# A change to a kernel

A Trainium2 kernel in raw Bass. Each change is traced through the code before it is run; then its result is given, and at the end why.

## The inputs

From the reference program:

~~~python
D_MODEL = 1024
BATCH = 1
SEQ = 256
DEPTH = 2
N_MIXERS = 4
F32 = jnp.float32
ROPE_THETA = 10000.0
DEEPNORM_ALPHA = (2.0 * DEPTH) ** 0.25
DEEPNORM_BETA = (8.0 * DEPTH) ** -0.25
LN_EPS = 1e-5
NEG_INF = -1e30
D_FF = ((8 * D_MODEL + 3 * 256 - 1) // (3 * 256)) * 256
RWKV_HEAD_DIM = 64
RWKV_HEADS = D_MODEL // RWKV_HEAD_DIM
RWKV_LORA_DECAY = 64
RWKV_LORA_ICLR = 64
RWKV_LORA_GATE = 128
RWKV_GN_EPS = 64e-5
GDN_HEAD_DIM = 128
GDN_HEADS = D_MODEL // GDN_HEAD_DIM
GDN_CONV = 4
GDN_CHUNK = 64
GDN_QKV = 3 * GDN_HEADS * GDN_HEAD_DIM
GDN_PROJ = 4 * GDN_HEADS * GDN_HEAD_DIM + 2 * GDN_HEADS
DIFF_HEADS = 8
DIFF_HEAD_DIM = D_MODEL // (2 * DIFF_HEADS)
ATTN_Q_BLOCK = 128
SWA_HEAD_DIM = 64
SWA_Q_HEADS = D_MODEL // SWA_HEAD_DIM
SWA_KV_HEADS = SWA_Q_HEADS // 8
SWA_WINDOW = 128
SWA_QKV = (SWA_Q_HEADS + 2 * SWA_KV_HEADS) * SWA_HEAD_DIM
N_META = 16
BLOCK = 128
SSD_HEADS = 8
SSD_HEAD_DIM = 64
SSD_D = SSD_HEADS * SSD_HEAD_DIM
SSD_GROUPS = 2
SSD_STATE = 64
def setup_inputs(seed=0):
    out = dict(first_inputs(seed))
    for name, value in second_inputs(seed + 1).items():
        if name != "x":
            out[name + "_2"] = value
    return out
def setup_inputs(seed=0):
    import zlib
    import numpy as np
    out = dict(_drawn_inputs(seed))
    spreads = {}
    factors = {'rwkv_w1': 8.0,
     'rwkv_w2': 8.0,
     'rwkv_a0': 5.752,
     'rwkv_k_k': 4.178,
     'rwkv_gn_g': 8.0,
     'rwkv_gn_b': 8.0,
     'gdn_norm_g': 8.0,
     'conv_b_2': 6.205,
     'd_skip_2': 8.0,
     'ssd_norm_g_2': 7.804,
     'fox_f_b_2': 27.984,
     'mla_q_norm_g_2': 8.0,
     'mla_kv_norm_g_2': 8.0}
    for name, (base, spread) in spreads.items():
        noise = np.random.default_rng([zlib.crc32(name.encode()), seed]).standard_normal(out[name].shape)
        drawn = base * np.exp(spread * noise) if base else spread * noise
        out[name] = jnp.asarray(drawn.astype(out[name].dtype))
    for name, factor in factors.items():
        out[name] = (out[name] * factor).astype(out[name].dtype)
    return out
~~~

## The kernel

This version passes the check below. Parts that the changes do not touch are left out, as marked.

~~~python
from contextlib import ExitStack
import numpy as np
import concourse.bass as bass
from concourse import mybir
ALU = mybir.AluOpType
ACT = mybir.ActivationFunctionType
F32 = mybir.dt.float32
F32R = mybir.dt.float32r
AX_X = mybir.AxisListType.X
P = 128
D = 1024
DT = D // P
SEQ = 256
META = 16
TALL = META + SEQ
DEPTH = 2
ALPHA = (2.0 * DEPTH) ** 0.25
FF = 2816
FT = FF // P
BLOCKS = 16
RING = 5
HIGHS = 3
SLOTS = 10
EPS_LN = 1e-5
NEG = -1e30
DECAY_SCALE = float(np.exp(-0.5))
BANKS = 8
PIECES = [(0, 1), (0, 0)] + [(0, q) for q in range(2, 6)] + [(1, q) for q in range(6)]
FIRST = 2
PIECE_SLABS = 4
ADA_SLABS = len(PIECES) * PIECE_SLABS
# ... lines 32 to 37 stand in the diff
        while len(m) % BLOCKS:
            m.append(("pad", 0, 0, 0))
    m += _dense("rwkv_k", 0, 8, 8)
    m += _dense("w1a1", 0, 1, 8)
    m += _dense("w2a2", 0, 8, 1)
    m += _dense("rwkv_r", 0, 8, 8)
    m += _dense("rwkv_v", 0, 8, 8)
    m += _dense("g1", 0, 1, 8)
# ... lines 46 to 71 stand in the diff
                m += _dense("ukv", i, 4, 1)
                m += _dense("mix_out", i, 8, 8)
# ... lines 74 to 77 left out
STAGES = ("ffn", "gdn", "ffn", "ffn", "mixer", "ffn", "ffn", "mixer", "ffn")
STAGE_SLABS = {"ffn": FT * 24 // BLOCKS, "gdn": -(-(1 + 32 * 8) // BLOCKS), "mixer": -(-(1 + 21 * 8) // BLOCKS)}
STAGE_AT = [sum(STAGE_SLABS[x] for x in STAGES[:n]) for n in range(len(STAGES) + 1)]
# ... lines 81 to 84 left out
def param_columns():
    cols, at = {}, 0
    def add(name, n):
        nonlocal at
        cols[name] = at
        at += n
# ... lines 91 to 116 left out
def constants():
    parts, cols, at = [], {}, 0
    def add(name, a):
        nonlocal at
        a = np.asarray(a, np.float32)
        full = np.zeros((P, a.shape[1]), np.float32)
        full[: a.shape[0]] = a
        cols[name] = at
        at += a.shape[1]
        parts.append(full)
# ... lines 127 to 139 left out
        add(f"level{l}", lv[l])
    add("hsel", np.concatenate([(np.arange(16)[None, :] == 2 * j + r // 64) for j in range(8)], 1))
# ... lines 142 to 147 stand in the diff
    add("half", np.stack([i < 64, i >= 64], 1))
    add("half_fox", 64.0**-0.5 * np.stack([i < 64, i >= 64], 1))
# ... lines 150 to 159 left out
        self.sent, self.taken, self.last = {}, {}, None
    def sig(self, sem):
        self.sent[sem] = self.sent.get(sem, 0) + 1
        self.last = (sem, self.sent[sem])
        return sem
    def nth(self, sem, n=1):
        self.taken[sem] = self.taken.get(sem, 0) + n
        return self.taken[sem]
def first_and_second_block(nc, stream, ada, params, consts, xin, cin, meta, out):
# ... lines 169 to 173 left out
    nv, na, ng = nc.vector, nc.scalar, nc.gpsimd
    with ExitStack() as ctx:
        def sb(name, shape):
            return ctx.enter_context(nc.sbuf_tensor(name, shape, F32))
        def sem(name):
            return ctx.enter_context(nc.semaphore(name))
# ... lines 180 to 190 left out
        arena = over("arena", [P, SLOTS, DT, TALL], F32, arena_at)
# ... lines 192 to 198 left out
        one = sb("one", [P, 1])
        acc = sb("acc", [P, 2, D])
# ... lines 201 to 203 left out
        small = sb("small", [P, 3, TALL])
        silu_t = sb("silu_t", [P, 2, TALL])
# ... lines 206 to 210 left out
        cols = sb("cols", [P, 64])
# ... lines 212 to 214 left out
        bank = [ctx.enter_context(nc.psum_tensor(f"bank{b}", [P, 512], F32)) for b in range(BANKS)]
        slab_loaded = [sem(f"slab_loaded{s}") for s in range(RING)]
        slab_used = sem("slab_used")
        inputs_loaded, cond_loaded, consts_loaded = sem("inputs_loaded"), sem("cond_loaded"), sem("consts_loaded")
        ada_loaded = [sem(f"ada_loaded{n}") for n in range(HIGHS)]
        ada_used, first_piece, later_piece = sem("ada_used"), sem("first_piece"), sem("later_piece")
        piece_summed, ada_scaled = sem("piece_summed"), sem("ada_scaled")
        stored = sem("stored")
# ... lines 223 to 229 stand in the diff
        full_for_vector, full_for_scalar = full["vector"], full["scalar"]
        free = {r: [sem(f"bank{b}_free_by_{r}") for b in range(BANKS)] for r in ("vector", "scalar")}
        cond_ready = sem("cond_ready")
        gate_full, silu_ready = sem("gate_full"), sem("silu_ready")
# ... lines 234 to 239 stand in the diff
        v2p, a2p = sem("vector_result_for_tensor"), sem("scalar_result_for_tensor")
# ... lines 241 to 246 stand in the diff
            return arena[:, i, j, t0:t0 + T]
        def pc(name, j=0, rows=P, width=1):
            return par[0:rows, PC[name] + j:PC[name] + j + width]
        def cm(name, w=P, off=0, rows=P, r0=0):
            return con[r0:rows, CC[name] + off:CC[name] + off + w]
        ident = cm("ident")
        def input_high(stage, k, T):
            return input_parts[stage][:, k, TALL - T:TALL]
        def input_rest(k, T):
            return input_parts["low"][:, k, TALL - T:TALL]
        def hidden_high(f, T):
            return hidden_parts["high"][:, f, 0:T]
# ... lines 259 to 276 left out
        def xview(T):
            return TALL - T
# ... lines 279 to 316 left out
        def _(eng):
# ... lines 318 to 320 left out
            def freed(b):
                r = prev[b] or "vector"
                n = pe.nth(free[r][b], 1 if prev[b] else 0)
                prev[b] = None
                return free[r][b], n
            def mm(o, l, r, start=True, stop_=True, hold=False):
                ins = nc.tensor.matmul(o, l, r, start=start, stop=stop_, skip_group_check=True)
                if owed and not hold:
                    ins.then_inc(owed.pop(0), 1)
                return ins
# ... lines 331 to 335 left out
            def closing(b, reader):
                prev[b] = reader
                return full[reader][b]
            def told(b, reader):
                return full[reader][b]
# ... lines 341 to 354 left out
            def split_block(key):
                while M[at[0]][0] == "pad":
                    at[0] += 1
                n = at[0]
                assert M[n] == key, (M[n], key)
                s = n // BLOCKS
                q = HL.index(s)
                if n % BLOCKS == 0:
                    by_vector = sum(low_by_vector_engine(x) for x in range(q + 1))
                    if low_by_vector_engine(q):
                        eng.wait_ge(low_by_vector, by_vector)
                    else:
                        eng.wait_ge(low_by_gpsimd, q + 1 - by_vector)
                    left(s)
                at[0] += 1
                return high[:, q % HIGHS, n % BLOCKS, :], ring_low[:, s % RING, n % BLOCKS, :]
            def by_parts(o, w_high, w_low, x_high, x_low, first, last, signal=None):
# ... lines 372 to 374 left out
                if last and signal is not None:
                    m.then_inc(signal, 1)
# ... lines 377 to 382 stand in the diff
                    eng.wait_ge(*freed(b))
                    for k in range(DT):
                        split_product(bank[b][:, 0:T], (name, layer, n0 + n, k), input_high(stage, k, T),
                                      input_rest(k, T), k == 0, k == DT - 1, closing(b, reader))
                    prev[b] = freed_by or reader
            def project(name, layer, n_tiles, k_tiles, rhs, T, banks, reader, n0=0, ready=None, final=False, freed_by=None):
                for n in range(n_tiles):
                    b = banks[n % len(banks)]
                    eng.wait_ge(*freed(b))
                    for k in range(k_tiles):
# ... lines 393 to 396 left out
                        if k == k_tiles - 1:
                            m.then_inc(closing(b, reader), 1)
# ... lines 399 to 402 left out
            def residual(n):
# ... lines 404 to 459 stand in the diff
            def row_sums(src_slot, b, reader, sel, width, wait=None):
# ... lines 461 to 657 left out
            sum_piece(len(PIECES) - 1, 0, later_piece)
            out_projection("rwkv_out", 0, 8, lambda k: tl(5, k), SEQ)
# ... lines 660 to 670 stand in the diff
            for k in range(8):
# ... lines 672 to 678 stand in the diff
            row_sums(8, 4, "vector", "hsel8", 8)
# ... lines 680 to 779 left out
            def by_packed(o, lhs, rhs, hold):
                for i, (s0, sn) in enumerate(QT):
# ... lines 782 to 795 stand in the diff
                eng.wait_ge(*freed(4))
# ... lines 797 to 921 left out
            for l in range(DEPTH):
# ... lines 923 to 929 left out
                norm(T)
        @block.scalar
# ... lines 932 to 944 stand in the diff
                if q >= HIGHS:
                    eng.wait_ge(slab_used, HL[q - HIGHS] + 1)
                act(high[:, q % HIGHS], ring[:, s % RING], ACT.Copy).then_inc(a.sig(high_ready), 1)
            def scaled(a_slab):
                at = a_slab % HIGHS
                eng.wait_ge(ada_loaded[at], 16 * (a_slab // HIGHS + 1))
                for half in range(2):
                    k = 2 * (a_slab % PIECE_SLABS) + half
                    piece = a_slab // PIECE_SLABS
                    to = ada_ring[:, at, half] if k else acc[:, piece % 2]
                    if k == 0:
                        eng.wait_ge(piece_summed, piece - 1)
                    act(to, ada_ring[:, at, half], ACT.Copy, scale=cond[:, k:k + 1]).then_inc(a.sig(ada_scaled), 1)
            def norm_out(n, T, signal=input_high_ready):
                t0 = xview(T)
                for j in range(DT):
                    if j % 2 == 0:
                        eng.wait_ge(normed, a.nth(normed))
                    if n < len(STAGES):
                        act(input_high(STAGES[n], j, T), tl(9, j, T), ACT.Identity, bias=lnc[:, n, 1, j:j + 1],
                            scale=lnc[:, n, 0, j:j + 1]).then_inc(a.sig(signal), 1)
                        continue
                    act(tl(US, j, T, t0), tl(9, j, T), ACT.Identity, bias=lnc[:, n, 1, j:j + 1],
# ... lines 968 to 982 stand in the diff
                    eng.wait_ge(full_for_scalar[b], a.nth(full_for_scalar[b]))
                    act(dst(n), bank[b][:, 0:T], func, **{k: v(n) for k, v in kw.items()}).then_inc(a.sig(last if last and n == n_tiles - 1 else free["scalar"][b]), 1)
            eng.wait_ge(cond_loaded, 16)
            act(cond[:, :], cond[:, :], ACT.Silu).then_inc(a.sig(cond_ready), 1)
            eng.wait_ge(inputs_loaded, 48)
            B4 = [0, 1, 2, 3]
# ... lines 989 to 1041 left out
            act(slot(3)[:, :, 0:SEQ], slot(5)[:, :, 0:SEQ], ACT.Square).then_inc(a.sig(a2p), 1)
            eng.wait_ge(v2a, a.nth(v2a))
            act(small[0:16, 2, 0:SEQ], small[0:16, 2, 0:SEQ], ACT.Sqrt).then_inc(a.sig(a2v), 1)
            eng.wait_ge(ada_used, ADA_SLABS)
# ... lines 1046 to 1068 stand in the diff
                    weights_high(STAGE_AT[1] + HIGHS + n // 2)
            eng.wait_ge(*a.last)
            act(slot(8)[:, :, 0:SEQ], slot(2)[:, :, 0:SEQ], ACT.Square).then_inc(a.sig(astep), 1)
            act(slot(3)[:, :, 0:SEQ], slot(4)[:, :, 0:SEQ], ACT.Square).then_inc(a.sig(a2p), 1)
# ... lines 1073 to 1105 left out
            act(slot(8)[:, :, 0:SEQ], slot(7)[:, :, 0:SEQ], ACT.Square).then_inc(a.sig(a2p), 1)
            eng.wait_ge(v2a, a.nth(v2a))
            act(small[0:8, 2, 0:SEQ], small[0:8, 2, 0:SEQ], ACT.Sqrt).then_inc(a.sig(a2v), 1)
            first_highs(2)
# ... lines 1110 to 1127 stand in the diff
                        weights_high(STAGE_AT[4 + 3 * l] + HIGHS + n // 2)
                for n in range(13):
                    b = n % 4
                    eng.wait_ge(full_for_scalar[b], a.nth(full_for_scalar[b]))
# ... lines 1132 to 1160 left out
                for h in range(8):
                    for i, (s0, sn) in enumerate(QT):
# ... lines 1163 to 1165 left out
                        act(PKT[0:sn, h % 2, PK[i]:PK[i] + T - s0], bank[b][0:sn, o:o + T - s0], ACT.Exp,
                                 bias=cols[0:sn, 24 * i + 12 + h - 0:24 * i + 13 + h] if 0 else decay_col(i, h, sn)).then_inc(a.sig(a2v if i == 2 else astep), 1)
# ... lines 1168 to 1180 left out
                for h in range(8):
                    for i, (q0, qn) in enumerate(QT):
                        b, o = ((2 * (h % 2), 0), (2 * (h % 2), P), (2 * (h % 2) + 1, 0))[i]
                        eng.wait_ge(v2a, a.nth(v2a))
                        act(prob(h)[0:qn, i, 0:q0 + qn], bank[b][0:qn, o:o + q0 + qn], ACT.Exp,
                                 bias=cols[0:qn, 52 + i:53 + i], accum_out=cols[0:qn, 56 + i:57 + i]).then_inc(a.sig(a2v), 1)
                    if h:
                        turned(h - 1)
# ... lines 1189 to 1259 stand in the diff
                        eng.wait_ge(full_for_vector[p], v.nth(full_for_vector[p]))
                        nv.tensor_tensor(ZZ[:, 2 * p:2 * p + 2], bank[p][:, 0:256].rearrange("p (n f) -> p n f", n=2),
                                              over_tiles(cm(f"level{l}"), 2, P), ALU.mult).then_inc(v.sig(v2p), 1)
                    for p in range(2):
                        eng.wait_ge(full_for_vector[2 + p], v.nth(full_for_vector[2 + p]))
                        first = 0 if l < levels - 1 else 1
# ... lines 1266 to 1314 left out
            def lerp(i, s):
                for j in range(DT):
                    nv.scalar_tensor_tensor(out=tl(s, j), in0=tl(9, j), scalar=pc("mu", 8 * i + j),
                                                 in1=tl(US, j, SEQ, META), op0=ALU.mult, op1=ALU.add).then_inc(v.sig(lerp_ready), 1)
            lerp(1, 2)
# ... lines 1320 to 1326 stand in the diff
            lerp(0, 3)
# ... lines 1328 to 1496 left out
            def decay_rows():
                softplus(8, SEQ)
                R = lambda n: arena[0:8, 9, n, 0:SEQ]
                nv.tensor_scalar(R(6), R(7), cols[0:8, 48:49], -1.0, ALU.mult, ALU.mult).then_inc(v.sig(vstep), 1)
                eng.wait_ge(*v.last)
                for c in range(2):
                    cs = slice(P * c, P * c + P)
# ... lines 1504 to 1510 stand in the diff
            eng.wait_ge(full_for_vector[5], v.nth(full_for_vector[5]))
# ... lines 1512 to 1571 left out
                nv.tensor_tensor(cols[0:12, 50:51], pc(f"dtb{l}", rows=12), cm("sign12", 1, 0, 12), ALU.mult).then_inc(v.sig(v2a), 1)
# ... lines 1573 to 1611 left out
                    nv.tensor_scalar(tl(8, 4 + g, T), tl(2, 4, T), cm("half", 1, g), None, ALU.mult).then_inc(v.sig(vstep), 1)
# ... lines 1613 to 1687 left out
        def _(eng):
            g = Counts()
            g.sent[ada_used] = FIRST * PIECE_SLABS
            def rest(out, whole, part, signal):
                ng.tensor_tensor(out, whole, part, ALU.subtract).then_inc(signal, 1)
# ... lines 1693 to 1707 stand in the diff
                        rest(hidden_rest(f, T), tl(6 + f // DT, f % DT, T), hidden_high(f, T).bitcast(F32), hidden_low)
                for q in range(q0 + HIGHS, STAGE_AT[n + 1]):
# ... lines 1710 to 1712 left out
            for n in range(FIRST, len(PIECES)):
                for k in range(DT):
# ... lines 1715 to 1717 left out
                    if k:
                        if k > 1:
                            eng.wait_ge(*g.last)
# ... lines 1721 to 1726 stand in the diff
                    rest(input_parts["low"][:, :, 0:META], arena[:, US, :, 0:META],
                         input_parts["ffn"][:, :, 0:META].bitcast(F32), meta_low)
                stage(n, SEQ if n < 3 else TALL, SEQ if n < 4 else TALL)
def _pack_stream(x):
    def padded(a, rows=P, width=P):
        full = np.zeros((rows, width), np.float32)
# ... lines 1733 to 1767 left out
    for at, (name, layer, n, k) in enumerate(m):
# ... lines 1769 to 1779 left out
    cols = param_columns()
# ... lines 1781 to 1833 left out
~~~

## The check

Each version is built for the chip and then run in the instruction-level simulator with its race detector on. The run must end, and the outputs must be finite and agree with the reference within bounds. A version can fail by a data race, a semaphore race, a deadlock, NaN or inf, wrong values, a read of memory that it has not written, or a refusal by the build. The simulator fills memory that was never written with NaN and refuses most reads of bytes that still belong to an earlier tile.

## Change 1, to the kernel above

~~~diff
--- before.py
+++ after.py
@@ -32,6 +32,10 @@
 PROJ_SLABS = 14
 def _dense(name, layer, n_tiles, k_tiles):
     return [(name, layer, n, k) for n in range(n_tiles) for k in range(k_tiles)]
+def _first_four(tiles, k_tiles):
+    return [(*tile, k) for k in range(k_tiles) for tile in tiles]
+def ffn_first(gate, up, layer, up0):
+    return [(gate, layer, 0), (up, layer, up0), (gate, layer, 1), (up, layer, up0 + 1)]
 def manifest():
     m = []
     def whole_slab():
@@ -46,26 +50,31 @@
     m += _dense("g2", 0, 8, 1)
     m += _dense("rwkv_out", 0, 8, 8)
     whole_slab()
-    for n in range(FT):
+    m += _first_four(ffn_first("ffn_in", "ffn_in", 0, FT), 8)
+    for n in range(2, FT):
         m += [("ffn_in", 0, n, k) for k in range(8)] + [("ffn_in", 0, FT + n, k) for k in range(8)]
     m += _dense("ffn_out", 0, 8, FT)
+    m += _first_four([("gdn_in", 0, n) for n in range(4)], 8)
     m += [("gdn_ba", 0, 0, 0)]
-    m += _dense("gdn_in", 0, 32, 8)
+    m += _dense("gdn_in", 0, 32, 8)[32:]
     whole_slab()
     m += _dense("gdn_out", 0, 8, 8)
     whole_slab()
-    for n in range(FT):
+    m += _first_four(ffn_first("ffn_in", "ffn_in", 1, FT), 8)
+    for n in range(2, FT):
         m += [("ffn_in", 1, n, k) for k in range(8)] + [("ffn_in", 1, FT + n, k) for k in range(8)]
     m += _dense("ffn_out", 1, 8, FT)
     for i in range(DEPTH):
         for f in (1, 2):
             whole_slab()
-            for n in range(FT):
+            m += _first_four(ffn_first(f"gate{f}", f"up{f}", i, 0), 8)
+            for n in range(2, FT):
                 m += [(f"gate{f}", i, n, k) for k in range(8)] + [(f"up{f}", i, n, k) for k in range(8)]
             m += _dense(f"down{f}", i, 8, FT)
             if f == 1:
+                m += _first_four([("mix_in", i, n) for n in range(4)], 8)
                 m += [("dtf", i, 0, 0)]
-                m += _dense("mix_in", i, 19, 8)
+                m += _dense("mix_in", i, 19, 8)[32:]
                 m += _dense("kr", i, 2, 8)
                 whole_slab()
                 m += _dense("uq", i, 4, 2)
@@ -142,6 +151,7 @@
     add("hselT", np.concatenate([(np.arange(16)[:, None] == 2 * j + c // 64) for j in range(8)], 1))
     add("sel12", np.concatenate([np.repeat(np.arange(12)[:, None] == h, P, 1) for h in range(12)], 1))
     add("mean", np.full((P, P), 1.0 / D))
+    add("half_mean", np.full((P, P), 2.0 / D))
     add("sign12", np.where(np.arange(12) < 8, 1.0, -1.0)[:, None])
     add("hsel8", np.concatenate([np.repeat(np.arange(8)[None, :] == j, P, 0) for j in range(8)], 1))
     add("reset64", np.broadcast_to((np.arange(SEQ) % 64 != 0)[None, :], (P, SEQ)))
@@ -223,7 +233,7 @@
         high_ready = sem("weights_high_ready")
         low_by_gpsimd, low_by_vector = sem("weights_low_by_gpsimd"), sem("weights_low_by_vector")
         hidden_low = sem("hidden_low")
-        input_low, input_whole, meta_low, a2g = sem("input_low"), sem("input_whole"), sem("meta_low"), sem("meta_high")
+        input_low, meta_low, a2g = sem("input_low"), sem("meta_low"), sem("meta_high")
         output_ready = sem("output_ready")
         vstep, astep, pool_step = sem("vector_step"), sem("scalar_step"), sem("pool_step")
         full = {r: [sem(f"bank{b}_full_for_{r}") for b in range(BANKS)] for r in ("vector", "scalar")}
@@ -234,6 +244,8 @@
         up_full, hidden_ready = sem("up_full"), sem("hidden_ready")
         resid_ready = sem("resid_ready")
         centered, squared = sem("centered"), sem("squared")
+        square_added, base_ready, sums_ready = sem("square_added"), sem("residual_base_ready"), sem("base_sums_ready")
+        shift_ready, shift_squared = sem("shift_ready"), sem("shift_squared")
         var_ready, std_ready = sem("var_ready"), sem("std_ready")
         normed, input_high_ready = sem("normed"), sem("input_high_ready")
         lerp_ready, lerp_used = sem("lerp_ready"), sem("lerp_used")
@@ -241,6 +253,10 @@
         v2a, a2v = sem("vector_result_for_scalar"), sem("scalar_result_for_vector")
         p2v = sem("tensor_done_for_vector")
         XAS, US = 0, 1
+        def x_sums(half, T):
+            return acc[:, 0, TALL * half:TALL * half + T]
+        def square_sums(T):
+            return acc[:, 1, 0:T]
         def slot(i):
             return arena[:, i]
         def tl(i, j, T=SEQ, t0=0):
@@ -377,6 +393,21 @@
             def split_product(o, key, x_high, x_low, first, last, signal=None):
                 w_high, w_low = split_block(key)
                 by_parts(o, w_high, w_low, x_high, x_low, first, last, signal)
+            def first_four(stage, tiles, T, signals):
+                for b in range(4):
+                    eng.wait_ge(*freed(b))
+                for k in range(DT):
+                    eng.wait_ge(input_high_ready, pe.nth(input_high_ready))
+                    blocks = [split_block((*tile, k)) for tile in tiles]
+                    x_high, x_low = input_high(stage, k, T), input_rest(k, T)
+                    for b, (w_high, w_low) in enumerate(blocks):
+                        mm(bank[b][:, 0:T], w_high, x_high, k == 0, False)
+                        mm(bank[b][:, 0:T], w_low, x_high, False, False)
+                    eng.wait_ge(input_low, pe.nth(input_low))
+                    for b, (w_high, w_low) in enumerate(blocks):
+                        m = mm(bank[b][:, 0:T], w_high, x_low, False, k == DT - 1, hold=k == DT - 1)
+                        if k == DT - 1:
+                            m.then_inc(signals[b], 1)
             def project_by_parts(stage, name, layer, n_tiles, T, banks, reader, n0=0, freed_by=None):
                 for n in range(n_tiles):
                     b = banks[n % len(banks)]
@@ -404,56 +435,67 @@
                 while resid["got"] < n:
                     eng.wait_ge(resid_ready, pe.nth(resid_ready))
                     resid["got"] += 1
+            def shift(T):
+                for b in (1, 2, 3):
+                    eng.wait_ge(*freed(b))
+                mm(bank[3][:, 0:T], cm("half_mean"), x_sums(0, T), True, True, hold=True).then_inc(told(3, "vector"), 1)
+            def early_mean(T):
+                residual(7)
+                eng.wait_ge(*freed(4))
+                mm(bank[4][:, 0:T], cm("mean"), x_sums(0, T), True, False)
+                mm(bank[4][:, 0:T], cm("mean"), x_sums(1, T), False, False)
             def out_projection(name, layer, k_tiles, rhs, T, n0=0):
                 resid["got"] = 0
                 for n in range(DT):
                     b = 6 + n % 2
                     eng.wait_ge(*freed(b))
                     residual(n - 1)
+                    if n == 5:
+                        shift(T)
                     for k in range(k_tiles):
+                        if n == 7 and k == 5:
+                            early_mean(T)
                         m = mm(bank[b][:, 0:T], w((name, layer, n, k)), rhs(k), k == 0, k == k_tiles - 1,
                                hold=k == k_tiles - 1)
                         if k == k_tiles - 1:
                             m.then_inc(full["vector"][b], 1)
             def norm(T):
                 t0 = xview(T)
-                eng.wait_ge(*freed(4))
-                for j in range(DT):
-                    residual(j + 1)
-                    m = mm(bank[4][:, 0:T], cm("mean"), tl(XAS, j, T, t0), j == 0, j == DT - 1, hold=j == DT - 1)
-                    if j == DT - 1:
-                        m.then_inc(told(4, "vector"), 1)
                 eng.wait_ge(*freed(5))
-                for j in range(DT):
-                    if j % 2 == 0:
-                        eng.wait_ge(squared, pe.nth(squared))
-                    m = mm(bank[5][:, 0:T], cm("mean"), tl(9, j, T), j == 0, j == DT - 1, hold=j == DT - 1)
-                    if j == DT - 1:
-                        m.then_inc(told(5, "vector"), 1)
+                eng.wait_ge(square_added, pe.nth(square_added, 6))
+                mm(bank[5][:, 0:T], cm("mean"), square_sums(T), True, False)
+                residual(8)
+                mm(bank[4][:, 0:T], cm("mean"), tl(XAS, 7, T, t0), False, True, hold=True).then_inc(told(4, "vector"), 1)
+                eng.wait_ge(squared, pe.nth(squared, 8))
+                mm(bank[5][:, 0:T], cm("mean"), tl(9, 7, T), False, True, hold=True).then_inc(told(5, "vector"), 1)
             def ffn(name_g, name_u, name_d, layer, T, up0):
-                for b in range(4):
-                    eng.wait_ge(*freed(b))
-                for f in range(FT):
-                    if f >= 2:
+                first_four("ffn", ffn_first(name_g, name_u, layer, up0), T, (gate_full, up_full, gate_full, up_full))
+                for f in range(2, FT):
+                    if f >= 3:
                         eng.wait_ge(hidden_ready, pe.nth(hidden_ready))
-                    g, u = 2 * (f % 2), 2 * (f % 2) + 1
+                    else:
+                        eng.wait_ge(*freed(4))
+                        eng.wait_ge(*freed(5))
+                    g, u = 2 * (f % 3), 2 * (f % 3) + 1
                     for k in range(DT):
-                        if f == 0:
-                            eng.wait_ge(input_low, pe.nth(input_low))
                         split_product(bank[g][:, 0:T], (name_g, layer, f, k), input_high("ffn", k, T), input_rest(k, T),
                                       k == 0, k == 7, gate_full)
                     for k in range(DT):
                         split_product(bank[u][:, 0:T], (name_u, layer, up0 + f, k), input_high("ffn", k, T),
                                       input_rest(k, T), k == 0, k == 7, up_full)
-                pe.nth(hidden_ready, 2)
+                pe.nth(hidden_ready, 3)
                 resid["got"] = 0
                 for n in range(DT):
                     b = 6 + n % 2
                     eng.wait_ge(*freed(b))
                     residual(n - 1)
+                    if n == 5:
+                        shift(T)
                     for k in range(FT):
                         if n == 0:
                             eng.wait_ge(hidden_low, pe.nth(hidden_low))
+                        if n == 7 and k == 10:
+                            early_mean(T)
                         split_product(bank[b][:, 0:T], (name_d, layer, n, k), hidden_high(k, T),
                                       hidden_rest(k, T), k == 0, k == FT - 1, full["vector"][b])
                 left(at[0] // BLOCKS)
@@ -660,11 +702,12 @@
             norm(SEQ)
             ffn("ffn_in", "ffn_in", "ffn_out", 0, SEQ, FT)
             norm(SEQ)
+            first_four("gdn", [("gdn_in", 0, n) for n in range(4)], SEQ, [closing(b, "vector") for b in B4])
+            prev[0:4] = ["scalar"] * 4
             eng.wait_ge(*freed(4))
             eng.wait_ge(*freed(5))
             w_high, w_low = split_block(("gdn_ba", 0, 0, 0))
             for k in range(8):
-                eng.wait_ge(input_low, pe.nth(input_low))
                 c = slice(16 * k, 16 * k + 8)
                 by_parts(bank[4][0:8, 0:SEQ], w_high[:, c], w_low[:, c], input_high("gdn", k, SEQ),
                          input_rest(k, SEQ), k == 0, k == 7, told(4, "scalar"))
@@ -672,7 +715,7 @@
                 c = slice(16 * k + 8, 16 * k + 16)
                 by_parts(bank[5][0:8, 0:SEQ], w_high[:, c], w_low[:, c], input_high("gdn", k, SEQ),
                          input_rest(k, SEQ), k == 0, k == 7, told(5, "scalar"))
-            project_by_parts("gdn", "gdn_in", 0, 24, SEQ, B4, "vector", freed_by="scalar")
+            project_by_parts("gdn", "gdn_in", 0, 20, SEQ, B4, "vector", n0=4, freed_by="scalar")
             project_by_parts("gdn", "gdn_in", 0, 8, SEQ, B4, "scalar", n0=24)
             left(-(-at[0] // BLOCKS))
             eng.wait_ge(a2p, pe.nth(a2p))
@@ -782,14 +825,15 @@
                     m = mm(o[:, s0:T], lhs(i, sn), rhs[0:sn, PK[i]:PK[i] + T - s0], i == 0, i == 2, hold=hold and i == 2)
                 return m
             def mixer(l):
+                first_four("mixer", [("mix_in", l, n) for n in range(4)], T, [closing(b, "vector") for b in B4])
+                prev[0:4] = ["scalar"] * 4
                 eng.wait_ge(*freed(4))
                 w_high, w_low = split_block(("dtf", l, 0, 0))
                 for k in range(8):
-                    eng.wait_ge(input_low, pe.nth(input_low))
                     c = slice(12 * k, 12 * k + 12)
                     by_parts(bank[4][0:12, 0:T], w_high[:, c], w_low[:, c], input_high("mixer", k, T),
                              input_rest(k, T), k == 0, k == 7, told(4, "scalar"))
-                project_by_parts("mixer", "mix_in", l, 6, T, B4, "vector", freed_by="scalar")
+                project_by_parts("mixer", "mix_in", l, 2, T, B4, "vector", n0=4, freed_by="scalar")
                 project_by_parts("mixer", "mix_in", l, 13, T, B4, "scalar", n0=6)
                 project_by_parts("mixer", "kr", l, 1, T, [6], "vector")
                 eng.wait_ge(a2p, pe.nth(a2p))
@@ -932,13 +976,23 @@
         def _(eng):
             a = Counts()
             act = na.activation
-            def norm(T, last=False):
-                t0 = xview(T)
-                for q in range(4):
+            def norm(T, highs=()):
+                act(cols[0:1, 61:62], one[0:1, :], ACT.Sqrt).then_inc(a.sig(astep), 1)
+                for j in range(7):
                     eng.wait_ge(centered, a.nth(centered))
-                    act(arena[:, 9, 2 * q:2 * q + 2, 0:T], arena[:, XAS, 2 * q:2 * q + 2, t0:t0 + T], ACT.Square).then_inc(a.sig(squared), 1)
+                    if j >= 3:
+                        eng.wait_ge(square_added, a.nth(square_added))
+                    to = bank[1 + j % 2][:, 0:T] if j else square_sums(T)
+                    act(to, tl(9, j, T), ACT.Square).then_inc(a.sig(squared), 1)
+                    if j >= 5 and highs:
+                        weights_high(highs[j - 5])
+                a.nth(square_added, 2)
+                eng.wait_ge(centered, a.nth(centered))
+                act(tl(9, 7, T), tl(9, 7, T), ACT.Square).then_inc(a.sig(squared), 1)
+                eng.wait_ge(shift_ready, a.nth(shift_ready))
+                act(small[:, 0, 0:T], small[:, 0, 0:T], ACT.Square).then_inc(a.sig(shift_squared), 1)
                 eng.wait_ge(var_ready, a.nth(var_ready))
-                act(small[:, 1, 0:T], small[:, 0, 0:T], ACT.Sqrt).then_inc(a.sig(std_ready), 1)
+                act(small[:, 1, 0:T], small[:, 1, 0:T], ACT.Sqrt).then_inc(a.sig(std_ready), 1)
             def weights_high(q):
                 s = HL[q]
                 eng.wait_ge(slab_loaded[s % RING], 16 * (s // RING + 1))
@@ -968,15 +1022,22 @@
                              scale=lnc[:, n, 0, j:j + 1]).then_inc(a.sig(signal), 1)
             def ffn(n, T):
                 q0 = STAGE_AT[n]
+                weights_high(q0 + 2)
+                weights_high(q0 + 3)
                 for f in range(FT):
                     eng.wait_ge(gate_full, a.nth(gate_full))
-                    act(silu_t[:, f % 2, 0:T], bank[2 * (f % 2)][:, 0:T], ACT.Silu).then_inc(a.sig(silu_ready), 1)
-                    weights_high(q0 + HIGHS + f)
-                for q in range(q0 + HIGHS + FT, STAGE_AT[n + 1]):
+                    if f >= 2:
+                        eng.wait_ge(hidden_ready, a.nth(hidden_ready))
+                    act(silu_t[:, f % 2, 0:T], bank[2 * (f % 3)][:, 0:T], ACT.Silu).then_inc(a.sig(silu_ready), 1)
+                    weights_high(q0 + 4 + f)
+                a.nth(hidden_ready, 2)
+                for q in range(q0 + 4 + FT, STAGE_AT[n + 1]):
                     weights_high(q)
             def first_highs(n):
-                for q in range(HIGHS):
+                for q in range(2):
                     weights_high(STAGE_AT[n] + q)
+            def next_highs(n):
+                return (STAGE_AT[n], STAGE_AT[n] + 1)
             def copies(n_tiles, banks, dst, func=ACT.Copy, T=SEQ, last=None, **kw):
                 for n in range(n_tiles):
                     b = banks[n % len(banks)]
@@ -1046,23 +1107,24 @@
             first_highs(0)
             norm(SEQ), norm_out(0, SEQ)
             ffn(0, SEQ)
-            first_highs(1)
-            norm(SEQ), norm_out(1, SEQ)
+            norm(SEQ, next_highs(1)), norm_out(1, SEQ)
+            weights_high(STAGE_AT[1] + 2)
             rows8 = lambda n, T=SEQ, r=8: arena[0:r, 9, n, 0:T]
-            eng.wait_ge(full_for_scalar[4], a.nth(full_for_scalar[4]))
             eng.wait_ge(v2a, a.nth(v2a))
-            act(rows8(0), bank[4][0:8, 0:SEQ], ACT.Sigmoid).then_inc(a.sig(astep), 1)
-            eng.wait_ge(full_for_scalar[5], a.nth(full_for_scalar[5]))
-            act(rows8(1), bank[5][0:8, 0:SEQ], ACT.Identity, bias=pc("gdn_dtb", rows=8)).then_inc(a.sig(astep), 1)
-            eng.wait_ge(*a.last)
             def soft(r, T, alog):
                 act(rows8(2, T, r), rows8(1, T, r), ACT.Abs).then_inc(a.sig(astep), 1)
                 eng.wait_ge(*a.last)
                 act(cols[0:r, 48:49], pc(alog, rows=r), ACT.Exp).then_inc(a.sig(astep), 1)
                 act(rows8(2, T, r), rows8(2, T, r), ACT.Exp, scale=-1.0).then_inc(a.sig(a2v), 1)
-            soft(8, SEQ, "gdn_alog")
             for n in range(24):
                 b = n % 4
+                if n == 3:
+                    eng.wait_ge(full_for_scalar[4], a.nth(full_for_scalar[4]))
+                    act(rows8(0), bank[4][0:8, 0:SEQ], ACT.Sigmoid).then_inc(a.sig(astep), 1)
+                    eng.wait_ge(full_for_scalar[5], a.nth(full_for_scalar[5]))
+                    act(rows8(1), bank[5][0:8, 0:SEQ], ACT.Identity, bias=pc("gdn_dtb", rows=8)).then_inc(a.sig(astep), 1)
+                    eng.wait_ge(*a.last)
+                    soft(8, SEQ, "gdn_alog")
                 eng.wait_ge(v2a, a.nth(v2a))
                 act(tl((2, 4, 5)[n // 8], n % 8), XX[:, b].rearrange("p a f -> p (a f)"), ACT.Silu).then_inc(a.sig(free["scalar"][b]), 1)
                 if n % 2 == 0:
@@ -1110,18 +1172,19 @@
             norm(SEQ), norm_out(2, SEQ)
             ffn(2, SEQ)
             act(input_parts["ffn"][:, :, 0:META], arena[:, US, :, 0:META], ACT.Copy).then_inc(a.sig(a2g), 1)
-            first_highs(3)
-            norm(SEQ), norm_out(3, SEQ)
+            norm(SEQ, next_highs(3)), norm_out(3, SEQ)
             T = TALL
             QT = ((0, 128), (128, 128), (256, 16))
             def mixer(l):
-                eng.wait_ge(full_for_scalar[4], a.nth(full_for_scalar[4]))
+                weights_high(STAGE_AT[4 + 3 * l] + 2)
                 eng.wait_ge(v2a, a.nth(v2a))
-                act(rows8(1, T, 12), bank[4][0:12, 0:T], ACT.Identity, bias=cols[0:12, 50:51], scale=cm("sign12", 1, 0, 12)).then_inc(a.sig(astep), 1)
-                eng.wait_ge(*a.last)
-                soft(12, T, f"alog{l}")
                 for n in range(6):
                     b = n % 4
+                    if n == 3:
+                        eng.wait_ge(full_for_scalar[4], a.nth(full_for_scalar[4]))
+                        act(rows8(1, T, 12), bank[4][0:12, 0:T], ACT.Identity, bias=cols[0:12, 50:51], scale=cm("sign12", 1, 0, 12)).then_inc(a.sig(astep), 1)
+                        eng.wait_ge(*a.last)
+                        soft(12, T, f"alog{l}")
                     eng.wait_ge(v2a, a.nth(v2a))
                     act(tl(2, n, T), tl(3, 4 + b, T), ACT.Silu, bias=pc(f"conv_b{l}", n)).then_inc(a.sig(free["scalar"][b]), 1)
                     if n % 2 == 0:
@@ -1189,71 +1252,126 @@
                 turned(7)
             for l in range(DEPTH):
                 ffn(3 + 3 * l, T)
-                first_highs(4 + 3 * l)
-                norm(T), norm_out(4 + 3 * l, T)
+                norm(T, next_highs(4 + 3 * l)), norm_out(4 + 3 * l, T)
                 mixer(l)
                 first_highs(5 + 3 * l)
                 norm(T), norm_out(5 + 3 * l, T)
                 ffn(5 + 3 * l, T)
-                if l < DEPTH - 1:
-                    first_highs(6 + 3 * l)
-                norm(T)
+                norm(T, next_highs(6 + 3 * l) if l < DEPTH - 1 else ())
                 norm_out(6 + 3 * l, T, output_ready if l == DEPTH - 1 else input_high_ready)
         @block.vector
         def _(eng):
             v = Counts()
+            def over_tiles(ap, n, T):
+                return ap.unsqueeze(1).to_broadcast([P, n, T])
             def residual(T, coef=None, scale=1.0):
                 t0 = xview(T)
+                added = {}
+                squares = square_sums(T)
+                def less_shift(j):
+                    nv.tensor_tensor(tl(9, j, T), tl(XAS, j, T, t0), bank[3][:, 0:T], ALU.subtract).then_inc(v.sig(centered), 1)
+                def add_square(j):
+                    eng.wait_ge(squared, v.nth(squared, 2 if j == 1 else 1))
+                    if j > 1:
+                        eng.wait_ge(*added["squares"])
+                    nv.tensor_tensor(squares, squares, bank[1 + j % 2][:, 0:T], ALU.add).then_inc(v.sig(square_added), 1)
+                    added["squares"] = v.last
                 for j in range(DT):
                     b = 6 + j % 2
+                    by = coef(j) if coef else scale
+                    if j == 0:
+                        eng.wait_ge(sums_ready, v.nth(sums_ready))
                     eng.wait_ge(full_for_vector[b], v.nth(full_for_vector[b]))
+                    if j < 7:
+                        if j % 4:
+                            eng.wait_ge(*added["x"])
+                        s_ = x_sums(j // 4, T)
+                        nv.scalar_tensor_tensor(out=s_, in0=bank[b][:, 0:T], scalar=by, in1=s_,
+                                                op0=ALU.mult, op1=ALU.add).then_inc(v.sig(vstep), 1)
+                        added["x"] = v.last
                     nv.scalar_tensor_tensor(out=tl(XAS, j, T, t0), in0=bank[b][:, 0:T],
-                                                 scalar=coef(j) if coef else scale, in1=tl(XAS, j, T, t0),
+                                                 scalar=by, in1=tl(XAS, j, T, t0),
                                                  op0=ALU.mult, op1=ALU.add).then_inc(v.sig(resid_ready), 1)
-            def over_tiles(ap, n, T):
-                return ap.unsqueeze(1).to_broadcast([P, n, T])
+                    if j == 4:
+                        eng.wait_ge(full_for_vector[3], v.nth(full_for_vector[3]))
+                        for i in range(4):
+                            less_shift(i)
+                        nv.tensor_copy(small[:, 1, 0:T], bank[3][:, 0:T]).then_inc(v.sig(vstep), 1)
+                        add_square(1)
+                        add_square(2)
+                    if j >= 4:
+                        eng.wait_ge(resid_ready, v.sent[resid_ready])
+                        less_shift(j)
+                    if j in (4, 5, 6):
+                        add_square(j - 1)
+                    if j == 6:
+                        add_square(6)
+                v.nth(squared)
             def norm(n, T, done=None):
                 t0 = xview(T)
-                eng.wait_ge(*v.last)
                 eng.wait_ge(full_for_vector[4], v.nth(full_for_vector[4]))
-                for q in range(4):
+                nv.tensor_tensor(small[:, 0, 0:T], bank[4][:, 0:T], small[:, 1, 0:T], ALU.subtract).then_inc(v.sig(shift_ready), 1)
+                def center(q):
                     x = arena[:, XAS, 2 * q:2 * q + 2, t0:t0 + T]
-                    nv.tensor_tensor(x, x, over_tiles(bank[4][:, 0:T], 2, T), ALU.subtract).then_inc(v.sig(centered), 1)
+                    nv.tensor_tensor(x, x, over_tiles(bank[4][:, 0:T], 2, T), ALU.subtract).then_inc(v.sig(vstep), 1)
+                    return v.last
+                centers = [center(0)]
                 eng.wait_ge(full_for_vector[5], v.nth(full_for_vector[5]))
-                nv.tensor_scalar(small[:, 0, 0:T], bank[5][:, 0:T], 1.0, EPS_LN, ALU.mult, ALU.add).then_inc(v.sig(var_ready), 1)
+                eng.wait_ge(shift_squared, v.nth(shift_squared))
+                nv.scalar_tensor_tensor(out=small[:, 1, 0:T], in0=bank[5][:, 0:T], scalar=EPS_LN, in1=small[:, 0, 0:T],
+                                        op0=ALU.add, op1=ALU.subtract).then_inc(v.sig(var_ready), 1)
+                centers.append(center(1))
                 eng.wait_ge(std_ready, v.nth(std_ready))
                 nv.reciprocal(small[:, 2, 0:T], small[:, 1, 0:T]).then_inc(v.sig(vstep), 1)
                 eng.wait_ge(*v.last)
-                def normed_pair(q):
-                    nv.tensor_tensor(arena[:, 9, 2 * q:2 * q + 2, 0:T], arena[:, XAS, 2 * q:2 * q + 2, t0:t0 + T],
-                                     over_tiles(small[:, 2, 0:T], 2, T), ALU.mult).then_inc(v.sig(normed), 1)
+                def normed_tile(j):
+                    eng.wait_ge(*centers[j // 2])
+                    nv.tensor_tensor(tl(9, j, T), tl(XAS, j, T, t0), small[:, 2, 0:T], ALU.mult).then_inc(v.sig(normed), 1)
                     return v.last
                 if n == len(STAGES):
-                    for q in range(4):
-                        normed_pair(q)
+                    centers += [center(2), center(3)]
+                    for j in range(DT):
+                        normed_tile(j)
                     return
-                after = normed_pair(0)
+                after = [normed_tile(0), normed_tile(1)]
+                lows = 0
                 for q in range(4):
-                    before, after = after, normed_pair(q + 1) if q < 3 else None
-                    eng.wait_ge(*before)
+                    before = after
+                    wholes = []
                     for j in (2 * q, 2 * q + 1):
+                        eng.wait_ge(*before[j % 2])
                         nv.tensor_scalar(tl(US, j, T, t0), tl(9, j, T), lnc[:, n, 0, j:j + 1], lnc[:, n, 1, j:j + 1],
-                                         ALU.mult, ALU.add).then_inc(v.sig(input_whole), 1)
+                                         ALU.mult, ALU.add).then_inc(v.sig(vstep), 1)
+                        wholes.append(v.last)
+                    if q == 0:
+                        centers += [center(2), center(3)]
+                    for j in (2 * q, 2 * q + 1):
+                        eng.wait_ge(input_high_ready, v.nth(input_high_ready))
+                        eng.wait_ge(*wholes[j % 2])
+                        nv.tensor_tensor(input_rest(j, T), tl(US, j, T, t0), input_high(STAGES[n], j, T).bitcast(F32),
+                                         ALU.subtract).then_inc(v.sig(input_low), 1)
+                    if q < 3:
+                        after = [normed_tile(2 * q + 2), normed_tile(2 * q + 3)]
                 for j in range(DT):
                     nv.tensor_scalar(tl(XAS, j, T, t0), tl(9, j, T), lnc[:, n, 2, j:j + 1], lnc[:, n, 3, j:j + 1],
-                                          ALU.mult, ALU.add).then_inc(v.sig((done or vstep) if j == DT - 1 else vstep), 1)
+                                          ALU.mult, ALU.add).then_inc(v.sig(base_ready if j == DT - 1 else vstep), 1)
+                if done is not None:
+                    nv.memset(cols[:, 62:63], 0.0).then_inc(v.sig(done), 1)
             def weights_low(q):
                 eng.wait_ge(high_ready, q + 1)
                 nv.tensor_tensor(ring_low[:, HL[q] % RING], ring[:, HL[q] % RING], high[:, q % HIGHS].bitcast(F32),
                                  ALU.subtract).then_inc(low_by_vector, 1)
             def ffn(n, T):
                 q0 = STAGE_AT[n]
+                weights_low(q0 + HIGHS)
                 for f in range(FT):
                     eng.wait_ge(silu_ready, v.nth(silu_ready))
                     eng.wait_ge(up_full, v.nth(up_full))
-                    nv.tensor_tensor(tl(6 + f // DT, f % DT, T), silu_t[:, f % 2, 0:T], bank[2 * (f % 2) + 1][:, 0:T], ALU.mult).then_inc(v.sig(vstep), 1)
-                    nv.tensor_tensor(hidden_high(f, T), silu_t[:, f % 2, 0:T], bank[2 * (f % 2) + 1][:, 0:T], ALU.mult).then_inc(v.sig(hidden_ready), 1)
-                    weights_low(q0 + HIGHS + f)
+                    up = bank[2 * (f % 3) + 1][:, 0:T]
+                    nv.tensor_tensor(tl(6 + f // DT, f % DT, T), silu_t[:, f % 2, 0:T], up, ALU.mult).then_inc(v.sig(vstep), 1)
+                    nv.tensor_tensor(hidden_high(f, T), silu_t[:, f % 2, 0:T], up, ALU.mult).then_inc(v.sig(hidden_ready), 1)
+                    if f < FT - 1:
+                        weights_low(q0 + HIGHS + 1 + f)
             def inverse(levels):
                 for l in range(1, levels):
                     for p in range(2):
@@ -1320,7 +1438,7 @@
             lerp(3, 3)
             x = arena[:, XAS, :, META:TALL]
             nv.tensor_scalar(x, x, ALPHA, None, ALU.mult).then_inc(v.sig(vstep), 1)
-            nv.tensor_scalar(arena[:, XAS, :, 0:META], arena[:, US, :, 0:META], ALPHA, None, ALU.mult).then_inc(v.sig(vstep), 1)
+            nv.tensor_scalar(arena[:, XAS, :, 0:META], arena[:, US, :, 0:META], ALPHA, None, ALU.mult).then_inc(v.sig(base_ready), 1)
             eng.wait_ge(lerp_used, v.nth(lerp_used))
             lerp(4, 2)
             eng.wait_ge(lerp_used, v.nth(lerp_used))
@@ -1504,7 +1622,7 @@
                     nv.tensor_tensor_scan(R(4)[:, cs], cm("ones", P, 0, 8), R(6)[:, cs], 0.0, ALU.mult, ALU.add).then_inc(v.sig(vstep), 1)
             for n in range(24):
                 convolve(n, n % 4, XX[:, n % 4].rearrange("p a f -> p (a f)"), SEQ, "gdn_conv", 24)
-                if n == 3:
+                if n == 5:
                     decay_rows()
             eng.wait_ge(full_for_vector[4], v.nth(full_for_vector[4]))
             nv.tensor_scalar(small[0:8, 2, 0:SEQ], bank[4][0:8, 0:SEQ], 1.0, 1e-6, ALU.mult, ALU.add).then_inc(v.sig(vstep), 1)
@@ -1693,15 +1811,23 @@
             def weights_low(q):
                 eng.wait_ge(high_ready, q + 1)
                 rest(ring_low[:, HL[q] % RING], ring[:, HL[q] % RING], high[:, q % HIGHS].bitcast(F32), low_by_gpsimd)
+            def base_sums(T):
+                t0 = xview(T)
+                eng.wait_ge(base_ready, g.nth(base_ready))
+                for half, js in ((0, (1, 2, 3)), (1, (5, 6))):
+                    s_ = x_sums(half, T)
+                    for j in js:
+                        if j > 4 * half + 1:
+                            eng.wait_ge(*g.last)
+                        first = tl(XAS, 4 * half, T, t0) if j == 4 * half + 1 else s_
+                        ng.tensor_tensor(s_, first, tl(XAS, j, T, t0), ALU.add).then_inc(g.sig(sums_ready if j == 6 else pool_step), 1)
             def stage(n, T, Tn):
                 q0 = STAGE_AT[n]
                 weights_low(q0)
                 weights_low(q0 + 1)
-                for j in range(DT):
-                    eng.wait_ge(input_high_ready, g.nth(input_high_ready))
-                    eng.wait_ge(input_whole, g.nth(input_whole))
-                    rest(input_rest(j, Tn), tl(US, j, Tn, xview(Tn)), input_high(STAGES[n], j, Tn).bitcast(F32), input_low)
+                eng.wait_ge(input_low, g.nth(input_low, DT))
                 weights_low(q0 + 2)
+                base_sums(T)
                 if STAGES[n] == "ffn":
                     for f in range(FT):
                         eng.wait_ge(hidden_ready, g.nth(hidden_ready))
@@ -1721,6 +1847,8 @@
                         ng.tensor_tensor(acc[:, n % 2], acc[:, n % 2], w_k, ALU.add).then_inc(g.sig(ada_used if k % 2 else pool_step), 1)
                 eng.wait_ge(*g.last)
                 ng.tensor_copy(acc[:, n % 2, 0:1], acc[:, n % 2, 0:1]).then_inc(later_piece, 1)
+            eng.wait_ge(piece_summed, len(PIECES) - 1)
+            base_sums(SEQ)
             for n in range(len(STAGES)):
                 if n == 3:
                     eng.wait_ge(a2g, 1)
~~~

### Trace

1. Hunks in order.
- Manifest: `_first_four` puts the first four tiles k-major; FFN tiles 0 and 1, gdn_in 0..3, mix_in 0..3; gdn_ba and dtf move after 32 blocks.
- Constant `half_mean` = 2/D, 128 columns more.
- Semaphores: `input_whole` removed; `square_added`, `base_ready`, `sums_ready`, `shift_ready`, `shift_squared` added.
- `x_sums` and `square_sums` in `acc`.
- Tensor: `first_four`, `shift`, `early_mean`, new `norm`, FFN over three bank pairs (0..5), gdn and mixer heads.
- Scalar: new `norm`, `weights_high` order, FFN.
- Vector: new `residual`, `norm`, `ffn`, `decay_rows` at n == 5.
- GpSimd: `base_sums`, low parts moved to vector.

2. Manifest against consumers. FFN: 4·8 = 32 blocks are slabs q0, q0+1; `tiles` order is gate0, up0, gate1, up1 within k, and `first_four` calls `split_block((*tile, k))` in that order. gdn: 32 blocks, gdn_ba, then `_dense(...)[32:]` = tiles 4..31; the consumer takes 20 from n0=4, then 8 from n0=24. Mixer: 4, dtf, tiles 4,5, then 13 from 6: 19. Slab counts unchanged. Keys match.

3. `acc` layout: [P, 2, 1024]. x_sums(1,272) is columns 272..543 of row 0; squares in row 1. acc's old use is the ada pieces: 12 pieces, `acc[:, n % 2]`, n = 0..11. GpSimd waits `piece_summed >= 11` before the first `base_sums(SEQ)`. `piece_summed` is waited by scalar as `piece - 1`, so it counts pieces; `sum_piece(len(PIECES) - 1, 0, later_piece)` precedes the first out_projection. Its wait at piece 11 needs `piece_summed >= 10`, so numbering piece n complete = n+1 or n is a question. If piece p is written once `piece_summed >= p-1`, acc[p%2] was last used by piece p-2, so completion of p-2 gives p-1: the count is pieces done. Then 11 means pieces 0..10 done, and piece 11, in acc row 1, may still be read. `base_sums` writes row 0 only, last used by piece 10. Row 1 is written by scalar's `square_sums` after `centered`, which follows bank 3's shift, issued by tensor in out_projection n=5, after sum_piece(11) on an in-order matmul queue. Closed.

4. First `base_ready`: vector scales XAS, US·ALPHA with base_ready on the last. The first increments vstep for the SEQ range, and base_ready follows on the same engine in order. Strict FIFO and per-operation drain give start order; write of the META:TALL range by the previous instruction is complete only if the following one's completion implies it. Completion of a later vector instruction comes after the earlier one, as the sites for `resid_ready` also assume. GpSimd reads tiles 0..6. Base_ready count: one here, one per norm with n < 9. Consumers: the extra `base_sums(SEQ)` plus one per stage, nine: ten total. Producers: one initial plus norms n = 0..8 gives ten. Balanced. T: the base in stage n uses T for the coming residual; SEQ for n<3, TALL after. Norm n=2 writes only SEQ of XAS, stage n=2 T=SEQ; norm n=3 (vector `residual`) reads TALL? Scalar: `norm(SEQ, next_highs(3)), norm_out(3, SEQ)`, then ffn(3, T). XAS META part is ready since the start. Stage 3 `base_sums(TALL)` reads both. Good.

5. x sums. Half 0: tiles 1,2,3 added to tile 0; half 1: tile 4 + 5 + 6. Residual adds bank·scale for j = 0..3 in half 0 and 4..6 in half 1; the mean adds tile 7 from XAS. `half_mean` 2/D on four tiles = 512 channels: mean of half. WAR: vector residual j=0 updates XAS tile 0 after `sums_ready`, which sits on j==6, the last. `if j % 4: wait added["x"]`: j=0 and 4 have nothing earlier in their half. Tensor's shift reads x_sums(0) at n == 5 after `residual(4)`, meaning resid_ready count ≥ 4, i.e. tiles 0..3 XAS updated; the x_sums update precedes each. early_mean after residual(7): tiles 0..6. Good. `if j in ...` covers order.

6. Shift. `for b in (1, 2, 3): wait freed(b)`, setting prev None. `mm(..., hold=True)` to bank 3, `told(3,"vector")`. prev[3] = None afterwards, so the next `freed(3)` does `pe.nth(free["vector"][3], 0)`, which waits on an old count; does anything guard bank 3 reads by vector (less_shift through j=7, then add_square uses banks 1,2) before the next stage writes? The next `first_four` waits input_high_ready, which follows normed, which follows centered work on vector. Vector's order places less_shift before. Closed. Banks 1 and 2: scalar writes, vector reads, all before norm ends.

Are banks 0..5 really free after an FFN? In ffn, prev must be None for banks 0..5: first_four calls freed(0..3) and gives signals gate_full/up_full, prev unset. Bank 4, 5: freed at f==2. Last three tiles f = 19,20,21 use pairs 1,2,0: banks 2/3, 4/5, 0/1. `pe.nth(hidden_ready, 3)` only takes the count, and the shift writes bank 3 at n=5, after hidden_low waits at n=0 for all 22 f's, `hidden_low` following hidden_ready. So vector and scalar reads are done. Closed.

hidden_ready counts: f=3..21 waits 19, +3 = 22. First wait at f=3 gives 1 = f 0 done: pair 0 free. Good.

7. Squares on tensor: `pe.nth(square_added, 6)`: vector add_square(1..6) = six. Scalar: j=3..6 waits four, then +2 = six. Scalar at j=3 writes bank 1+1=2, last held j=1 (bank 2); square_added ≥1 is add_square(1). j=4 writes bank 1, held j=2, ≥2. j=5: ≥3, add_square(3) reads bank 2. Good. Scalar `squared` counts: j=0..6 seven, tile 7 eighth. Vector add_square(1) waits 2, then each 1 to 6: total 7, then `v.nth(squared)` 8. Tensor +8. Good.

Deadlock question: add_square(3) at j=4, needs squared(3), which needs centered 4 and square_added 1: present. add_square(4) at j=5 needs square_added ≥2. j=6: add_square(5), (6) need centered 7: less_shift(6) precedes. Good.

8. PSUM collisions: scalar squares into bank 1/2 while vector adds from the same bank. At j=4 scalar writes bank 1 after square_added 2; vector add_square(3) reads bank 2. Scalar square 3 writes bank 2 after add 1, while add 2 reads bank 1. Square j=4 on bank 1 runs while vector reads bank 2. Square j=1 → bank 2, j=2 → bank 1, waited. No clash.

Bank 3 has vector readers only. Banks 6/7 alternate as before.

9. Variance: mean of (x−s)² minus (mean−s)². `small[:,0]` = mean − shift, squared; var = bank5 + eps − small0. `small[:,1]` read by shift op, then overwritten by var; scalar Sqrt in place. The copy bank3→small1 is vstep without a wait before norm's read, with many vector instructions and waits between (resid_ready waits at sent value for later instructions). Closed by `eng.wait_ge(resid_ready, v.sent[resid_ready])`.

norm's `center(0)` reads XAS tile 0,1 and 2q: tile 7's less_shift and tensor's read of XAS 7? center(3) comes after std_ready, after bank5 full, later than the bank 4 matmul. Vector center(0) waits full 4. GpSimd no. less_shift reads XAS tiles before. Closed.

Tile 9 WAR: normed_tile(7) writes tl(9,7), after tensor's square read: bank 5 full. Tiles 0..6 of slot 9 read by scalar before squared 8. But residual's `less_shift` writes slot 9 tiles during out_projection or the down product. Who reads slot 9 then?

10. Slot 9 users. FFN: `tl(6 + f // DT, f % DT, T)` for f up to 21 gives slots 6,7,8 (22 tiles: slot 8, tile 5). `hidden_parts` and `input_parts` are aliases whose lines are left out. In passing code slot 9 was first written in norm (scalar Square) after bank 4's mean, so all of the last projection had been read. Now at j=4 vector writes slot 9 tiles 0..3 while the tensor engine is still running n = 5..7 of the projection. If hidden_parts overlays slot 9, this would be a race; its layout is unseen. For rwkv_out, rhs is `tl(5, k)`; slot 9 not read. The final norm's XAS read of norm_out reads tl(9) before the next. Mixer/gdn out projection rhs is unseen. Hidden high takes 22 tiles in an unseen place, and the old norm's writes needed no such room during the product.

11. `acc` during later stages: is it reused in gdn or mixer? `sb("acc", [P, 2, D])`, XX is unseen. x_sums stay live from base_sums, early in stage n, through the mixer to its residual. If XX, PKT or similar overlaid acc, it would clash; no printed line shows it.

12. `small` in the interval: `small[:, 1]` is written at j=4 of residual, with the mixer's users done by then. Scalar's `cols[0:1, 61:62]` writes a scratch column; mixer uses `cols[.., 56+i:57+i]`, up to 58. `done` memset on column 62. Free by the printed ranges.

13. `first_four` input_low: tensor waits input_high k+1, then input_low k+1. Vector computes low after input_high_ready and `wholes`. Vector's own wait count: one per j, 8 per norm. Final norm uses output_ready and returns. The vector writes `input_rest` WAR: the previous stage's reads are long done. The signals of the `owed` list go to mm calls without `hold`; the last x_low matmul of each bank holds. In `first_four`, multiple groups are open in different banks 0..3, start at k==0 in each. In early_mean bank 4 is held open while bank 7's group continues: separate banks. Later `eng.wait_ge(*freed(5))` in norm. Freed(4) in early_mean: mixer prev[4] handled.

14. Scalar/tensor cycle on weights. Tensor first_four needs slabs q0, q0+1; `first_highs` now 2, or `highs` inside norm at j=5,6: `weights_high(q)` waits `slab_used >= HL[q-3]+1`. For q = STAGE_AT[n+1], q−3 is the third last slab of this stage; for q+1, the second last slab. Scalar is at j=5, before its squares of tiles 6: order is act square 5, weights_high(q), square 6, weights_high(q+1). Tensor during n=7 must get past early_mean at k=10: residual(7) needs vector tile 6. The last projection slabs: FFN 22·24 = 528 blocks = 33 slabs; down n=7 is blocks 506..527; third last slab is 480..495, second last 496..511. Second last is marked used at block 512, n=7, k=6; `early_mean` comes at k=10, block 516. Third last is used at block 496. `left(s)` at the start of slab 32 happens before early_mean. To reach block 506 tensor needs residual(6): tile 5 of vector, whose wait precedes. Vector at j=5 runs add_square(4), needing squared 5 (j=4), scalar not blocked yet. At j=4 add_square(3) fine. resid_ready for j=5 comes before add_square(4). For j=6: resid_ready before add_square(5), which needs square 5, done before weights_high(q). Square 6 needs slab 30 used, at block 496 (n=6, k=12): tensor needs only residual(5). Good. weights_high(q+1): slab 31 used at 512, needs residual(6), vector j=5. But left() signalling goes through `owed` on the next mm with `hold` false: k=6 mm is not held. Good.
Before that, slab 32 itself needs its high and low parts: `weights_high(q0+4+f)` runs to f=21 → q0+25, then loop to q0+32. Scalar issued those before norm. Low: GpSimd `for q in range(q0 + HIGHS, ...)` unseen partly; vector does q0+3..q0+3+21 = q0+24, total 22 as before. Matches the passing split.

15. Scalar FFN: `weights_high(q0+2)`, `(q0+3)`, then f: q0+4+f. q0+3 needs slab q0 used. Tensor uses q0, q0+1 in first_four without q0+2: slab q0 used at entry to q0+1. Fine. At f=0, scalar waits gate_full (after q0+1), silu, weights_high(q0+4): slab q0+1 used, signalled on entering q0+2, f=2 of tensor. Entering q0+2 requires its low by GpSimd: `weights_low(q0 + 2)` after input_low 8. And low_by_vector count for q0+3: vector `weights_low(q0 + HIGHS)` ahead of f=0; needs high_ready q0+4. Scalar f=1: gate 1 full, weights_high(q0+5): slab q0+2 used. Tensor f=2 consumes slab q0+2 (gate2 8, up2 8), waits only freed 4/5, then entering q0+3 `left`. But `freed` and hidden_ready: at f=3, tensor waits hidden_ready 1 before split_block, and the `left(s)` for slab q0+2 comes after that wait. Vector f=0 needs silu 0 and up 0, both done: hidden_ready 1 precedes weights_low(q0+4), no cycle. Scalar f=2: waits gate 2 full, hidden_ready 1; weights_high(q0+6) needs q0+3 used, tensor f=4 entry, needing hidden_ready 2 from vector f=1. Vector f=0 weights_low(q0+4) needs high q0+4: done at scalar f=0. Good. f=1 weights_low(q0+5): scalar f=1. No cycle. Vector `a.nth(hidden_ready,2)`: 20 waits + 2 = 22.

silu_t slot f%2: scalar at f=2 waits hidden_ready 1. Good.

16. GpSimd against FFN start: stage does `base_sums(T)` between `weights_low(q0+2)` and hidden; needs base_ready at norm end, vector's eight XAS writes, no dependency on tensor. For gdn/mixer, `weights_low` of later q waits; fine. `base_sums` reads XAS after norm; vector residual waits sums_ready.

17. Mixer/gdn head. Scalar gdn: `weights_high(STAGE_AT[1]+2)`, then at `n % 2 == 0` `weights_high(STAGE_AT[1] + HIGHS + n // 2)`: n=0 → q0+3 requires slab q0 used: ok. n=2 → q0+4 requires slab q0+1 used: on entering q0+2, whose first block is gdn_ba. The tensor first waits `freed(4)` and `freed(5)`, free. n=3 waits bank 4 full: tensor computes it from slab q0+2, ready. Vector: convolve n before v2a; decay_rows at n == 5 needs a2v from soft at scalar n=3, while vector convolve(4), (5) need tiles 4,5: tensor needs `freed(0)` scalar-freed, n=0 ok, 1 ok. Scalar n=3's own v2a wait from vector n=3. Slot 9 rows8(0..2) writes by scalar after norm_out: is vector norm's read of slot 9 complete? Scalar first `wait v2a` (the `done` memset, after XAS writes reading tl(9)). Good. Mixer: vector's decay at which n is unseen; for the mixer, soft now comes at n == 3 and the vector's softplus site is not in the diff. Before, scalar's soft came first, so its a2v could be consumed by vector even before convolve(0). If it sat before convolve 2, the new order would be a cycle; its line is unseen.

18. Weighing. Counts, banks, slabs and orders in printed lines close. The riskiest new access is `less_shift` writing slot 9 during the projection, and the long-lived sums in `acc`; the closing lines seen are `tl(6 + f // DT, ...)` ending in slot 8 and acc as a plain `sb`. No printed line shows a fault, so the forecast is a pass, with unseen overlays as the remaining doubt.

Verdict before the run: it passes the check (chance of passing: 66 in 100).

### Result

The version failed with a data race.

~~~text
RaceCondition: Single-core race (core 0)
READ(arena_53) without proper synchronization with prior op WRITE(arena_53) which is DVE instruction #597, but this READ is only synchronized with DVE instructions through #596.
Prior Instruction I-20141 : DVE TensorTensor wait:S[vector_step]>=195 out=[dt.float32@arena_53_set+19856:[[21760, 128], [1, 256]]] in=[dt.float32@arena_53_set+288:[[21760, 128], [1, 256]], dt.float32@small_set+544:[[816, 128], [1, 256]]] op=AluOpType.mult  update:S[normed]++1
Current Instruction I-17106 : ACT Activation out=[dt.float32r@input_ffn_55_set+288:[[2176, 128], [1, 256]]] in=[dt.float32@arena_53_set+19856:[[21760, 128], [1, 256]], dt.float32@lnc_set+9:[[320, 128], [1, 1]], dt.float32@lnc_set+1:[[320, 128], [1, 1]], 0] func=ActivationFunctionType.Identity  update:S[input_high_ready]++1
~~~

## Why change 1 failed

Another version passed the same check. Against the failing version:

~~~diff
--- before.py
+++ after.py
@@ -702,7 +702,7 @@
             norm(SEQ)
             ffn("ffn_in", "ffn_in", "ffn_out", 0, SEQ, FT)
             norm(SEQ)
-            first_four("gdn", [("gdn_in", 0, n) for n in range(4)], SEQ, [closing(b, "vector") for b in B4])
+            first_four("gdn", [("gdn_in", 0, n) for n in range(4)], SEQ, [told(b, "vector") for b in B4])
             prev[0:4] = ["scalar"] * 4
             eng.wait_ge(*freed(4))
             eng.wait_ge(*freed(5))
@@ -825,7 +825,7 @@
                     m = mm(o[:, s0:T], lhs(i, sn), rhs[0:sn, PK[i]:PK[i] + T - s0], i == 0, i == 2, hold=hold and i == 2)
                 return m
             def mixer(l):
-                first_four("mixer", [("mix_in", l, n) for n in range(4)], T, [closing(b, "vector") for b in B4])
+                first_four("mixer", [("mix_in", l, n) for n in range(4)], T, [told(b, "vector") for b in B4])
                 prev[0:4] = ["scalar"] * 4
                 eng.wait_ge(*freed(4))
                 w_high, w_low = split_block(("dtf", l, 0, 0))
@@ -1012,8 +1012,7 @@
             def norm_out(n, T, signal=input_high_ready):
                 t0 = xview(T)
                 for j in range(DT):
-                    if j % 2 == 0:
-                        eng.wait_ge(normed, a.nth(normed))
+                    eng.wait_ge(normed, a.nth(normed))
                     if n < len(STAGES):
                         act(input_high(STAGES[n], j, T), tl(9, j, T), ACT.Identity, bias=lnc[:, n, 1, j:j + 1],
                             scale=lnc[:, n, 0, j:j + 1]).then_inc(a.sig(signal), 1)
~~~

`normed` changed its unit and one consumer did not. Vector used to signal it once per pair, four times per norm. Now `normed_tile(j)` signals once per tile, eight times. The untouched `norm_out` still runs `if j % 2 == 0:` before `eng.wait_ge(normed, a.nth(normed))`, so it takes four.

The message names the first effect. In `arena`, slot 9 starts at 9·8·272 = 19584, so 19856 is tile 1. The `lnc` offsets 9 and 1 are bias and scale for n = 0, j = 1. Scalar waited for `normed` 1 (tile 0, DVE #596, by the message's count), then read tile 1 with no wait on #597. In the kernel before the change, one increment covered both tiles.

The shortfall also grows. At the second norm the first wait asks for 5 where 8 have already been sent, so Scalar may read slot 9 once its own Sqrt is issued, before the reciprocal (not run). The repair's unconditional wait per `j` takes eight, and cures it. The rule that engines synchronise only through semaphores is in the Trainium skill's architecture overview, so the race is real on a chip too: stale values can reach the projections.

The other two edits remove a separate fault. `closing(b, "vector")` sets `prev[b]` while the arguments are evaluated, before `first_four` calls `freed(b)`.

The trace in hindsight. Steps 4, 10 and 17 name `norm_out`, but no step checked its wait on `normed`. Step 1 lists the new vector `norm`, and steps 7, 13 and 15 recount `square_added`, `squared`, `input_low` and `hidden_ready`, but `normed` is never counted. `.then_inc(v.sig(normed), 1)` inside `normed_tile(j)`, called once per tile, set against `if j % 2 == 0:` in the consumer, gives 8 sent and 4 taken. The hunk removing `normed_pair` showed that the unit had changed. Step 18's claims that the counts in printed lines close and that no printed line shows a fault are therefore false.

Step 13 also passed over the signal list. For banks 0 to 3, `prev` is None after the FFN, yet `[closing(b, "vector") for b in B4]` makes it "vector" first. `freed(b)` then takes one more `free["vector"][b]`, for a read that never happened, likely a deadlock (not run). Step 6 says that the next `freed(3)` takes 0 from the count; that holds before an FFN, but not before the gdn and mixer heads of this version. The passing version has `told`, so that fault is gone there.

Step 15 calls `a.nth(hidden_ready, 2)` Vector's; it is Scalar's. Its total of 22 is right.

To carry over. When a change alters how many times a semaphore is incremented per round, recount every wait on it, those in functions the diff leaves alone included. Where a helper with a side effect is called in an argument list, remember that the side effect happens before any of the callee's own bookkeeping, and trace it in that order.
